# Even three-way token tiling and 32-column matmul pieces in the mixture-of-experts stage

A Trainium2 kernel in raw Bass, reviewed for correctness before it was run.

## The reference

~~~python
import jax
import jax.numpy as jnp
from jax import lax
import numpy as np
D_MODEL = 1024
BATCH = 1
SEQ = 256
DEPTH = 2
DEC_BATCH = 8
DEC_SEQ = 1
PAST_LEN = 2048
PAGE_SIZE = 128
HEAD_SIZE = 64
N_HEADS = D_MODEL // HEAD_SIZE
DECAY_LORA = 64
AAA_LORA = 64
GATE_LORA = 128
CONV_WIDTH = 31
D_FF = ((8 * D_MODEL // 3 + 127) // 128) * 128
N_EXPERTS = 8
TOP_K = 2
D_FF_EXPERT = D_FF // 2
N_RWKV = (DEPTH + 1) // 2
N_CONV = DEPTH // 2
RMS_EPS = 1e-6
LN_EPS = 1e-5
GN_EPS = 64e-5
kernel_name = "rwkv7_conformer_conv_hybrid_adaln_step"
def rms_norm(x, g):
    xf = x.astype(jnp.float32)
    y = xf * lax.rsqrt(jnp.mean(xf * xf, axis=-1, keepdims=True) + RMS_EPS)
    return (y * g.astype(jnp.float32)).astype(x.dtype)
def adaln(c, w, b, n):
    p = jax.nn.silu(c) @ w + b
    return jnp.split(p, n, axis=-1)
def modulate(h, shift, scale):
    return h * (1 + scale[:, None, :]) + shift[:, None, :]
def rwkv7_time_mix(h, shift_prev, s0, mu, w_r, w_k, w_v, w_o, w0, w1, w2, a0, a1, a2,
                   g1, g2, k_k, k_a, r_k, lnx_g, lnx_b):
    B, T, D = h.shape
    f32 = jnp.float32
    h_prev = jnp.concatenate([shift_prev[:, None, :].astype(h.dtype), h[:, :-1]], axis=1)
    xx = h_prev - h
    xr, xw, xk, xv, xa, xg = [h + xx * mu[i] for i in range(6)]
    r = xr @ w_r
    k = xk @ w_k
    v = xv @ w_v
    w_raw = (w0 + jnp.tanh(xw @ w1) @ w2).astype(f32)
    log_decay = -jnp.exp(-jax.nn.softplus(-w_raw) - 0.5)
    a = jax.nn.sigmoid((a0 + (xa @ a1) @ a2).astype(f32))
    g = jax.nn.sigmoid(xg @ g1) @ g2
    def heads(t):
        return t.astype(f32).reshape(B, T, N_HEADS, HEAD_SIZE)
    kk = heads(k * k_k)
    kk = kk / jnp.maximum(jnp.sqrt(jnp.sum(kk * kk, axis=-1, keepdims=True)), 1e-12)
    k_eff = k.astype(f32) * (1 + (a - 1) * k_a.astype(f32))
    rh, kh, vh, ah = heads(r), heads(k_eff), heads(v), heads(a)
    decay = jnp.exp(heads(log_decay))
    def tm(t):
        return jnp.swapaxes(t, 0, 1)
    def step(S, inp):
        r_t, w_t, k_t, v_t, a_t, b_t = inp
        sa = jnp.einsum('bhij,bhj->bhi', S, a_t)
        S = S * w_t[:, :, None, :] + sa[..., None] * b_t[:, :, None, :] + v_t[..., None] * k_t[:, :, None, :]
        y = jnp.einsum('bhij,bhj->bhi', S, r_t)
        return S, y
    s_final, ys = lax.scan(step, s0.astype(f32),
                           (tm(rh), tm(decay), tm(kh), tm(vh), tm(-kk), tm(kk * ah)))
    y = jnp.swapaxes(ys, 0, 1)
    mean = jnp.mean(y, axis=-1, keepdims=True)
    var = jnp.mean(jnp.square(y - mean), axis=-1, keepdims=True)
    yn = ((y - mean) * lax.rsqrt(var + GN_EPS)).reshape(B, T, D) * lnx_g.astype(f32) + lnx_b.astype(f32)
    bonus = (jnp.sum(rh * kh * r_k.astype(f32), axis=-1, keepdims=True) * vh).reshape(B, T, D)
    out = ((yn + bonus).astype(h.dtype) * g) @ w_o
    return out, h[:, -1], s_final.astype(h.dtype)
def conformer_conv(h, buf, pw1_w, pw1_b, dw_w, dw_b, ln_g, ln_b, pw2_w, pw2_b):
    D = h.shape[-1]
    u = h @ pw1_w + pw1_b
    u = u[..., :D] * jax.nn.sigmoid(u[..., D:])
    full = jnp.concatenate([buf.astype(u.dtype), u], axis=1)
    z = lax.conv_general_dilated(full, dw_w[:, None, :].astype(u.dtype), window_strides=(1,),
                                 padding='VALID', dimension_numbers=('NWC', 'WIO', 'NWC'),
                                 feature_group_count=D) + dw_b
    zf = z.astype(jnp.float32)
    mean = jnp.mean(zf, axis=-1, keepdims=True)
    var = jnp.mean(jnp.square(zf - mean), axis=-1, keepdims=True)
    zn = ((zf - mean) * lax.rsqrt(var + LN_EPS) * ln_g.astype(jnp.float32) + ln_b.astype(jnp.float32)).astype(h.dtype)
    out = jax.nn.silu(zn) @ pw2_w + pw2_b
    return out, full[:, -(CONV_WIDTH - 1):, :]
def swiglu(h, w1, w3, w2):
    return (jax.nn.silu(h @ w1) * (h @ w3)) @ w2
def moe_swiglu(h, router_w, router_b, w1, w3, w2):
    logits = (h @ router_w + router_b).astype(jnp.float32)
    top_v, top_i = lax.top_k(logits, TOP_K)
    gates = jax.nn.softmax(top_v, axis=-1)
    combine = jnp.sum(jax.nn.one_hot(top_i, N_EXPERTS, dtype=jnp.float32) * gates[..., None], axis=-2)
    y = jnp.zeros_like(h)
    for e in range(N_EXPERTS):
        y = y + combine[..., e:e + 1].astype(h.dtype) * swiglu(h, w1[e], w3[e], w2[e])
    return y
def run_trunk(x, c, wkv0, shift0, conv0, shared, rw, cv, ffn, moe, fin):
    ada_w, ada_b, norm_mix_g, norm_ffn_g = shared
    wkv_out, shift_out, conv_out = [], [], []
    for i in range(DEPTH):
        j = i // 2
        sh1, sc1, gt1, sh2, sc2, gt2 = adaln(c, ada_w[i], ada_b[i], 6)
        h = modulate(rms_norm(x, norm_mix_g[i]), sh1, sc1)
        if i % 2 == 0:
            o, last, s = rwkv7_time_mix(h, shift0[j], wkv0[j], *[p[j] for p in rw])
            shift_out.append(last)
            wkv_out.append(s)
        else:
            o, buf = conformer_conv(h, conv0[j], *[p[j] for p in cv])
            conv_out.append(buf)
        x = x + gt1[:, None, :] * o
        h = modulate(rms_norm(x, norm_ffn_g[i]), sh2, sc2)
        if i % 2 == 0:
            f = swiglu(h, *[p[j] for p in ffn])
        else:
            f = moe_swiglu(h, *[p[j] for p in moe])
        x = x + gt2[:, None, :] * f
    final_g, final_ada_w, final_ada_b = fin
    sh, sc = adaln(c, final_ada_w, final_ada_b, 2)
    y = modulate(rms_norm(x, final_g), sh, sc)
    return y, jnp.stack(wkv_out), jnp.stack(shift_out), jnp.stack(conv_out)
def setup_inputs(seed: int = 0) -> dict:
    key = jax.random.key(seed)
    keys = jax.random.split(key, 64)
    cnt = [0]
    def nxt():
        cnt[0] += 1
        return keys[cnt[0] - 1]
    def nrm(shape, scale):
        return jax.random.normal(nxt(), shape, jnp.float32) * scale
    def unif(shape, lo, hi):
        return jax.random.uniform(nxt(), shape, jnp.float32, lo, hi)
    D = D_MODEL
    dinv = D ** -0.5
    A, C = N_RWKV, N_CONV
    inp = {}
    inp['x_prompt'] = nrm((BATCH, SEQ, D), 1.0)
    inp['x_sample'] = nrm((DEC_BATCH, DEC_SEQ, D), 1.0)
    inp['state_wkv'] = nrm((A, DEC_BATCH, N_HEADS, HEAD_SIZE, HEAD_SIZE), 0.3)
    inp['state_shift'] = nrm((A, DEC_BATCH, D), 1.0)
    inp['state_conv'] = nrm((C, DEC_BATCH, CONV_WIDTH - 1, D), 0.5)
    inp['c_prompt'] = nrm((BATCH, D), 1.0)
    inp['c_sample'] = nrm((DEC_BATCH, D), 1.0)
    inp['ada_w'] = nrm((DEPTH, D, 6 * D), 0.5 * dinv)
    inp['ada_b'] = nrm((DEPTH, 6 * D), 0.02)
    inp['norm_mix_g'] = 1.0 + nrm((DEPTH, D), 0.05)
    inp['norm_ffn_g'] = 1.0 + nrm((DEPTH, D), 0.05)
    inp['rw_mu'] = unif((A, 6, D), 0.0, 1.0)
    inp['rw_wr'] = nrm((A, D, D), dinv)
    inp['rw_wk'] = nrm((A, D, D), dinv)
    inp['rw_wv'] = nrm((A, D, D), dinv)
    inp['rw_wo'] = nrm((A, D, D), dinv)
    inp['rw_w0'] = unif((A, D), -5.5, -0.5)
    inp['rw_w1'] = nrm((A, D, DECAY_LORA), dinv)
    inp['rw_w2'] = nrm((A, DECAY_LORA, D), 0.1)
    inp['rw_a0'] = nrm((A, D), 0.1)
    inp['rw_a1'] = nrm((A, D, AAA_LORA), dinv)
    inp['rw_a2'] = nrm((A, AAA_LORA, D), 0.5 * AAA_LORA ** -0.5)
    inp['rw_g1'] = nrm((A, D, GATE_LORA), dinv)
    inp['rw_g2'] = nrm((A, GATE_LORA, D), GATE_LORA ** -0.5)
    inp['rw_kk'] = 0.85 + nrm((A, D), 0.05)
    inp['rw_ka'] = 1.0 + nrm((A, D), 0.05)
    inp['rw_rk'] = nrm((A, N_HEADS, HEAD_SIZE), 0.1)
    inp['rw_lnx_g'] = 1.0 + nrm((A, D), 0.05)
    inp['rw_lnx_b'] = nrm((A, D), 0.01)
    inp['cv_pw1_w'] = nrm((C, D, 2 * D), dinv)
    inp['cv_pw1_b'] = nrm((C, 2 * D), 0.01)
    inp['cv_dw_w'] = nrm((C, CONV_WIDTH, D), CONV_WIDTH ** -0.5)
    inp['cv_dw_b'] = nrm((C, D), 0.01)
    inp['cv_ln_g'] = 1.0 + nrm((C, D), 0.05)
    inp['cv_ln_b'] = nrm((C, D), 0.01)
    inp['cv_pw2_w'] = nrm((C, D, D), dinv)
    inp['cv_pw2_b'] = nrm((C, D), 0.01)
    inp['ffn_w1'] = nrm((A, D, D_FF), dinv)
    inp['ffn_w3'] = nrm((A, D, D_FF), dinv)
    inp['ffn_w2'] = nrm((A, D_FF, D), D_FF ** -0.5)
    inp['moe_router_w'] = nrm((C, D, N_EXPERTS), dinv)
    inp['moe_router_b'] = nrm((C, N_EXPERTS), 0.01)
    inp['moe_w1'] = nrm((C, N_EXPERTS, D, D_FF_EXPERT), dinv)
    inp['moe_w3'] = nrm((C, N_EXPERTS, D, D_FF_EXPERT), dinv)
    inp['moe_w2'] = nrm((C, N_EXPERTS, D_FF_EXPERT, D), D_FF_EXPERT ** -0.5)
    inp['final_g'] = 1.0 + nrm((D,), 0.05)
    inp['final_ada_w'] = nrm((D, 2 * D), 0.5 * dinv)
    inp['final_ada_b'] = nrm((2 * D,), 0.02)
    return inp
def reference(x_prompt, x_sample, state_wkv, state_shift, state_conv, c_prompt, c_sample,
              ada_w, ada_b, norm_mix_g, norm_ffn_g,
              rw_mu, rw_wr, rw_wk, rw_wv, rw_wo, rw_w0, rw_w1, rw_w2, rw_a0, rw_a1, rw_a2,
              rw_g1, rw_g2, rw_kk, rw_ka, rw_rk, rw_lnx_g, rw_lnx_b,
              cv_pw1_w, cv_pw1_b, cv_dw_w, cv_dw_b, cv_ln_g, cv_ln_b, cv_pw2_w, cv_pw2_b,
              ffn_w1, ffn_w3, ffn_w2,
              moe_router_w, moe_router_b, moe_w1, moe_w3, moe_w2,
              final_g, final_ada_w, final_ada_b):
    shared = (ada_w, ada_b, norm_mix_g, norm_ffn_g)
    rw = (rw_mu, rw_wr, rw_wk, rw_wv, rw_wo, rw_w0, rw_w1, rw_w2, rw_a0, rw_a1, rw_a2,
          rw_g1, rw_g2, rw_kk, rw_ka, rw_rk, rw_lnx_g, rw_lnx_b)
    cv = (cv_pw1_w, cv_pw1_b, cv_dw_w, cv_dw_b, cv_ln_g, cv_ln_b, cv_pw2_w, cv_pw2_b)
    ffn = (ffn_w1, ffn_w3, ffn_w2)
    moe = (moe_router_w, moe_router_b, moe_w1, moe_w3, moe_w2)
    fin = (final_g, final_ada_w, final_ada_b)
    b = x_prompt.shape[0]
    dt = x_prompt.dtype
    zero_wkv = jnp.zeros((N_RWKV, b, N_HEADS, HEAD_SIZE, HEAD_SIZE), dt)
    zero_shift = jnp.zeros((N_RWKV, b, D_MODEL), dt)
    zero_conv = jnp.zeros((N_CONV, b, CONV_WIDTH - 1, D_MODEL), dt)
    y_prompt, wkv_prompt, shift_prompt, conv_prompt = run_trunk(
        x_prompt, c_prompt, zero_wkv, zero_shift, zero_conv, shared, rw, cv, ffn, moe, fin)
    y_sample, wkv_sample, shift_sample, conv_sample = run_trunk(
        x_sample, c_sample, state_wkv, state_shift, state_conv, shared, rw, cv, ffn, moe, fin)
    return (y_prompt, y_sample, wkv_prompt, shift_prompt, conv_prompt, wkv_sample, shift_sample, conv_sample)
_drawn_inputs = setup_inputs
def setup_inputs(seed=0):
    import zlib
    import numpy as np
    out = dict(_drawn_inputs(seed))
    spreads = {}
    factors = {'rw_lnx_g': 5.383,
     'rw_lnx_b': 23.898,
     'cv_pw1_b': 5.704,
     'cv_dw_b': 8.0,
     'cv_ln_g': 3.858,
     'cv_ln_b': 36.889,
     'cv_pw2_b': 26.127,
     'moe_router_b': 14.717,
     'norm_ffn_g': 2.705}
    for name, (base, spread) in spreads.items():
        noise = np.random.default_rng([zlib.crc32(name.encode()), seed]).standard_normal(out[name].shape)
        drawn = base * np.exp(spread * noise) if base else spread * noise
        out[name] = jnp.asarray(drawn.astype(out[name].dtype))
    for name, factor in factors.items():
        out[name] = (out[name] * factor).astype(out[name].dtype)
    return out
~~~

## The kernel before

This version passed the check below.

Parts that the change does not touch are left out, as marked.

~~~python
from contextlib import ExitStack
import concourse.bass as bass
from concourse import mybir
F32 = mybir.dt.float32
I32 = mybir.dt.int32
ALU = mybir.AluOpType
ACT = mybir.ActivationFunctionType
AX = mybir.AxisListType.X
D = 1024
NB = D // 128
SEQ = 256
NS = 8
T = SEQ + NS
NC = 1 + NS
C = 64
NCH = SEQ // C
CW = 31
TAPS = 18
NG = 1
NV = 6
NF = 22
NE = 8
FE = 11
CAP = 96
NJ = NE + (2 * T) // CAP
BIG = 4096.0
RMS_EPS, LN_EPS, GN_EPS = 1e-6, 1e-5, 64e-5
DECAY = -0.6065306597126334
PCOL, _n = {}, 0
for _name, _w in (("ada_b", 112), ("norm_mix_g", 16), ("norm_ffn_g", 16), ("mu", 48), ("w0", 8), ("a0", 8),
                  ("kk", 8), ("ka", 8), ("rk", 8), ("lnx_g", 8), ("lnx_b", 8), ("pw1_b", 16), ("dw_b", 8),
                  ("ln_g", 8), ("ln_b", 8), ("pw2_b", 8), ("final_g", 8), ("dw", NB * CW)):
    PCOL[_name] = _n
    _n += _w
NPAR = _n
SLOT = 2048
MSLOT = 3 * D
# ... lines 38 to 51 left out
def build(nc, io):
    ctx = ExitStack()
    with ctx:
        arena = ctx.enter_context(nc.sbuf_tensor("arena", [128, 53100], F32))
# ... lines 56 to 90 left out
        gain = keep(NB, NC)
        smt = keep(2, NB, NS)
        eps = keep(4)
        csil = keep(NB, NC)
# ... lines 95 to 97 left out
        tri = keep(128)
        iota_c = keep(CAP)
        iota_e = keep(NE)
        eidx = keep(16)
        shb = keep(NB, NC)
        shf = keep(NB, NS)
        rwt = keep(NB, NE)
        rbr = keep(NE)
# ... lines 106 to 124 left out
        sp0 = ck + 1024 * 19
        smp = at(sp0, 6 * NB, NS)
        sst = [at(sp0 + 384 + 512 * n, NS, C) for n in range(2)]
        sq1, sq2, sq3 = (at(sp0 + 384 + 1024 + 512 * n, NS, C) for n in range(3))
        ecl = at(sp0 + 384 + 2560, NB, NCH)
        assert sp0 + 384 + 2560 + 32 <= 53100
# ... lines 131 to 143 left out
        zz = at(cvb + NB * (SEQ + CW - 1), NB, T)
        cbuf = at(cvb + NB * (SEQ + CW - 1) + 2112, NB * NS, CW)
        cprd = at(cvb + NB * (SEQ + CW - 1) + 2112 + NB * NS * CW, NB * NS, CW)
        gtap = at(cvb + NB * (SEQ + CW - 1) + 2112 + 2 * NB * NS * CW, 2, SEQ)
        glf = at(cvb, 2, T)
        gl = at(r2e, 2, T)
        NDG = (NF * T - 2 * T) // 128
        diag = at(r2e + 2 * T, NDG, 128)
        ring3 = [at(base + MSLOT * n, MSLOT) for n in range(FE)]
        mo = base + FE * MSLOT
        htm = at(mo, 3, D)
        he = at(mo + 3072, FE, CAP)
        sel = at(mo + 3072 + 1056, 3, CAP)
        selg = at(mo + 3072 + 1056 + 288, 3, CAP)
        selt = at(mo + 3072 + 1056 + 576, T)
        yout = at(mo + 3072 + 1056 + 576 + 264, D)
        mt0 = mo + 3072 + 1056 + 576 + 264 + 1024
        lg = at(mt0, 3, NE)
        sc1 = at(mt0 + 24, 3, NE)
        sc2 = at(mt0 + 48, 3, NE)
        oh1 = at(mt0 + 72, 3, NE)
        oh2 = at(mt0 + 96, 3, NE)
# ... lines 166 to 177 left out
        mx = at(mt0 + 564, 6)
        silm = at(mt0 + 644, 2, CAP)
        assert mt0 + 644 + 192 <= 53100, mt0 + 964
        jobi = ctx.enter_context(nc.sbuf_tensor("jobi", [1, 8], I32))
        bank = [ctx.enter_context(nc.psum_tensor(f"bank{n}", [128, 512], F32)) for n in range(8)]
        SEMS = """consts masks c_in csil par_in x_in lora_in shift_in conv_in router_in ada_mm ada_row ada_tr ada_ev
# ... lines 184 to 187 left out
            tap_g tapped_g diag conv_mm conv_ev ln_mean ln_centered ln_square ln_root ln_scaled z_ready logits
            tokmajor tok_ev ranks_in ranked sel selg gath xe_ev w13 sil hev job y_ev sel_t selt_ev scat
            scat_ev curr curg x_job diff ediff joblist y_out shift_o wkv_o conv_o shb_ready table dve_chain
            pool_chain""".split()
        sems = {name: ctx.enter_context(nc.semaphore(name)) for name in SEMS}
        S = sems.__getitem__
        slot_in = [ctx.enter_context(nc.semaphore(f"slot_in{n}")) for n in range(12)]
        mslot_in = [ctx.enter_context(nc.semaphore(f"mslot_in{n}")) for n in range(FE)]
        cfull = [ctx.enter_context(nc.semaphore(f"chunk_bank_full{n}")) for n in range(4)]
        pfull = [ctx.enter_context(nc.semaphore(f"out_bank_full{n}")) for n in range(2)]
        pfree = [ctx.enter_context(nc.semaphore(f"out_bank_free{n}")) for n in range(2)]
# ... lines 199 to 213 left out
        HEAD = """M MT X- q NT q P2 P2T q SA- q QBT U2 q P4 P4T q Y- q S- q QKT q U3
# ... lines 215 to 229 left out
                    n_sb += 1
                elif nm[-1] != "-":
                    STEPS.append(("prod", c, nm))
                elif c:
                    STEPS.append(("prod", c - 1, nm[:-1]))
        for nm in "q q X q q SA q q g2 Y S q q".split():
            if nm == "q":
                ada_quarter()
            else:
                STEPS.append((nm,) if nm == "g2" else ("prod", NCH - 1, nm))
        STEPS.append(("ada", 28, 3))
        GORD = [st_[1:] for st_ in STEPS if st_[0] == "prod"]
        GK = {key: k for k, key in enumerate(GORD)}
        LAST = {"M": "P", "MT": "M64", "S": "S0"}
        def gbank(c, nm):
            k = GK[c, nm]
            return bank[2 + k % 4], k % 4, k // 4 + 1
        def gfree(c, nm):
            k = GK[c, nm] - 4
            if k < 0:
                return None
            c, nm = GORD[k]
            return "e_" + LAST.get(nm, nm), c + 1 + (nm == "S")
        PORD = []
        for nm, k in (("lw1", 1), ("la1", 1), ("lg1", 1), ("w", NB), ("a", NB), ("k", NB), ("r", 4), ("kks", NB), ("r", NB),
                      ("v", 4), ("bon", NB), ("v", NB), ("smp", 3 * NB), ("g2", NB), ("gnm", NB), ("gnb", NB), ("wo", NB),
                      ("up", NF), ("down", NB), ("pw1", NB), ("pw2", NB)):
            PORD += [(nm, n) for n in range(k) if (nm, n) not in PORD]
        PK = {key: k for k, key in enumerate(PORD)}
        def pbank(key):
            k = PK[key]
            return bank[k % 2], k % 2, k // 2 + 1
        def pwait_full(eng, key):
            eng.wait_ge(pfull[pbank(key)[1]], pbank(key)[2])
        def pwait_taken(eng, key):
            eng.wait_ge(pfree[pbank(key)[1]], pbank(key)[2])
        def consumed(eng, key):
            kind, n = key
            if kind == "ada":
                eng.wait_ge(S("ada_mm"), n + 1)
            elif kind == "rkv":
                pwait_full(eng, ("krv"[n // 4], 2 * (n % 4) + 1))
            elif kind in ("wo", "pw2"):
                pwait_full(eng, (kind, 2 * n + 1))
            elif kind == "g2":
                pwait_full(eng, ("g2", NB - 1))
            elif kind == "up":
                eng.wait_ge(S("ff_up"), n + 1)
            elif kind == "pw1":
                eng.wait_ge(S("glu_mm"), n + 1)
            elif kind == "down":
                pwait_full(eng, ("down", n // 2))
        DIAGS = sorted({CW * m for m in range(NB - NV)} | {q for q in range(NDG, CW * (NB - NV), NDG)})
        TAPS_V = []
        for n in range(NG, NV, 2):
            TAPS_V += [(n + q, w) for w in range(CW) for q in range(min(2, NV - n))]
        TAP_AT = {t: k for k, t in enumerate(TAPS_V)}
        SCAT = (6, 2, 3, 7)
        TOK = [(0, 128), (128, 256), (256, T)]
        block = ctx.enter_context(nc.Block())
        @block.sync
        def _(sp):
            sp.dma_start(csil[:, :, :], io["c"]).then_inc(S("c_in"), 16)
            for n, (key, w, s) in enumerate(plan):
                if before[n]:
                    consumed(sp, before[n])
                if n == n_first:
                    sp.wait_ge(cfull[gbank(NCH - 1, "S")[1]], gbank(NCH - 1, "S")[2])
                dst, _, _ = piece_of[key]
                src = io[key[0]] if key[0] == "g2" else io[key[0]][key[1]]
                sp.dma_start(dst, src).then_inc(slot_in[s], 16)
                if n == 1:
                    sp.dma_start(par, io["par"]).then_inc(S("par_in"), 16)
                if n == 3:
                    sp.dma_start(x[:, :, :], io["x"]).then_inc(S("x_in"), 16)
                if n == 7:
                    sp.dma_start(shf[:, :, :], io["shift"]).then_inc(S("shift_in"), 16)
                    sp.dma_start(lo1[:, :, :], io["lo1"]).then_inc(S("lora_in"), 16)
                    sp.dma_start(lo2, io["lo2"]).then_inc(S("lora_in"), 16)
                if key == ("up", 8):
                    pwait_taken(sp, ("wo", NB - 1))
                    sp.dma_start(cbuf[:, :, 0:CW - 1], io["conv"]).then_inc(S("conv_in"), 16)
                    sp.dma_start(rwt[:, :, :], io["rw"]).then_inc(S("router_in"), 16)
                    sp.dma_start(rbr[0:1, :], io["rb"]).then_inc(S("router_in"), 16)
            last = {s: key for key, w, s in plan}
            for f in range(FE):
                for s in range(12):
                    if s * SLOT < (f + 1) * MSLOT and f * MSLOT < (s + 1) * SLOT:
                        consumed(sp, last[s])
                if (f + 1) * MSLOT > 12 * SLOT:
                    pwait_full(sp, ("pw2", NB - 1))
                    sp.wait_ge(S("conv_o"), 32)
                sp.dma_start(ring3[f], io["moe"][f]).then_inc(mslot_in[f], 16)
            def stream(expert, j):
                for f in range(FE):
                    sp.wait_ge(S("job"), (j - 1) * FE + f + 1)
                    sp.dma_start(ring3[f], io["moe"][bass.ds(expert * FE + f, 1), :, :]
                                 .rearrange("a p n -> (a p) n")).then_inc(mslot_in[f], 16)
            with sp.Fori(1, NE) as j:
                stream(j, j)
            sp.wait_ge(S("joblist"), 1)
            extra = sp.value_load(jobi[0:1, 0:1], min_val=0, max_val=NJ - NE)
            with sp.If(extra > 0):
                with sp.Fori(0, extra) as m:
                    expert = sp.value_load(jobi[0:1, bass.ds(m + 1, 1)], min_val=0, max_val=NE - 1)
                    stream(expert, m + NE)
            for n in range(NB):
                sp.wait_ge(S("hadd"), 4 * NB + n + 1)
                sp.wait_ge(S("hsamp"), 5)
                sp.dma_start(io["y"][:, n, :], scr[:, n, :]).then_inc(S("y_out"), 16)
            sp.wait_ge(S("y_out"), 16 * NB)
            sp.wait_ge(S("shift_o"), 16)
            sp.wait_ge(S("wkv_o"), 16)
            sp.wait_ge(S("s_out"), 16 * NB)
            sp.wait_ge(S("conv_o"), 32)
        @block.tensor
        def _(pe):
# ... lines 347 to 446 left out
            NEED = {
# ... lines 448 to 549 left out
            hidden("pw1", lambda n: ("pw1", n), NB, "glu_gate", "glu_mm", modulated(3))
            for m in range(NB - NV):
                pwait_taken(pe, ("pw1", NV + m))
                for w in range(CW):
                    q = CW * m + w
                    if w == 0 or q in DIAGS:
                        pe.wait_ge(S("diag"), sum(d <= q for d in DIAGS))
                    ins = pe.matmul(bank[2 + m][:, 0:SEQ], diag[:, q % NDG, :], upad[:, NV + m, w:w + SEQ],
                                    start=(w == 0), stop=(w == CW - 1))
                ins.then_inc(S("conv_mm"), 1)
            pe.wait_ge(S("conv_done"), 1)
            def convolved(k):
                if k < NG:
                    pe.wait_ge(S("tap_g"), (k + 1) * CW)
                elif k < NV:
                    pe.wait_ge(S("tap"), TAP_AT[k, CW - 1] + 1)
                else:
                    pe.wait_ge(S("conv_ev"), k - NV + 1)
            channel_sum(zz, convolved, list(range(NG, NV - 2)) + list(range(NV, NB)) + list(range(NG)) + [NV - 2, NV - 1])
            channel_sum(scr, lambda k: pe.wait_ge(S("ln_square"), k + 1))
            dense("pw2", lambda m: ("pw2", m), lambda k: zz[:, k, :], ready=lambda k: pe.wait_ge(S("z_ready"), k + 1))
            channel_sum(scr, squares(4))
            pe.wait_ge(S("router_in"), 32)
            ready = modulated(4)
            pwait_taken(pe, ("pw2", NB - 1))
            pwait_taken(pe, ("pw2", NB - 2))
            for t, (a, b_) in enumerate(TOK):
                o = bank[0][0:b_ - a, 16 * t:16 * t + NE]
                for k in range(NB):
                    if t == 0:
                        ready(k)
                    pe.matmul(o, h[:, k, 1 + a:1 + b_], rwt[:, k, :], start=(k == 0), stop=False)
                ins = pe.matmul(o, ones[0:1, 0:b_ - a], rbr[0:1, :], start=False, stop=True)
            ins.then_inc(S("logits"), 1)
            for t, (a, b_) in enumerate(TOK):
                for g in range(2):
                    q = 2 * t + g
                    wait(pe, "tok_ev", q - 1)
                    for j in range(4):
                        ins = pe.transpose(bank[2 + q % 2][0:b_ - a, 128 * j:128 * j + 128],
                                           h[:, 4 * g + j, 1 + a:1 + b_], ident)
                    ins.then_inc(S("tokmajor"), 1)
            pe.wait_ge(S("ranks_in"), 1)
            for t, (a, b_) in enumerate(TOK):
                o = bank[0][0:b_ - a, 64 + 16 * t:64 + 16 * t + NE]
                for t2 in range(t):
                    pe.matmul(o, ones[:, 0:b_ - a], msk[:, t2, :], start=(t2 == 0), stop=False)
                pe.matmul(o, tri[0:b_ - a, 0:b_ - a], msk[0:b_ - a, t, :], start=(t == 0), stop=True)
            for t, (a, b_) in enumerate(TOK):
                ins = pe.matmul(bank[0][:, 128:128 + NE], ones[0:b_ - a, :], msk[0:b_ - a, t, :], start=(t == 0),
                                stop=(t == 2))
            ins.then_inc(S("ranked"), 1)
            pe.wait_ge(S("tok_ev"), 6)
            def gather(j):
                pe.wait_ge(S("sel"), j + 1)
                for g in range(2):
                    for q in range(4):
                        for t, (a, b_) in enumerate(TOK):
                            ins = pe.matmul(bank[4 + g][:, CAP * q:CAP * q + CAP],
                                            htm[0:b_ - a, t, 128 * (4 * g + q):128 * (4 * g + q) + 128],
                                            sel[0:b_ - a, t, :], start=(t == 0), stop=(t == 2))
                    ins.then_inc(S("gath"), 1)
            def down(j, f):
                pe.wait_ge(S("hev"), j * FE + f + 1)
                if f == 0:
                    wait(pe, "scat_ev", j * NB)
                for o in range(2):
                    ins = pe.matmul(bank[2 + o][0:CAP, :], he[:, f, :],
                                    ring3[f][:, 2 * D + 512 * o:2 * D + 512 * o + 512], start=(f == 0),
                                    stop=(f == FE - 1))
                ins.then_inc(S("job"), 1)
            def job(j):
                pe.wait_ge(S("xe_ev"), (j + 1) * 2)
                for f in range(FE):
                    pe.wait_ge(mslot_in[f], (j + 1) * 16)
                    w = ring3[f].rearrange("p (o k c) -> p o k c", o=3, k=NB)
                    if f >= 2:
                        pe.wait_ge(S("hev"), j * FE + f - 1)
                    for o in range(2):
                        for k in range(NB):
                            ins = pe.matmul(bank[f % 2][:, CAP * o:CAP * o + CAP], w[:, o, k, :], h[:, k, 0:CAP],
                                            start=(k == 0), stop=(k == NB - 1))
                    ins.then_inc(S("w13"), 1)
                    if f >= 1:
                        down(j, f - 1)
                down(j, FE - 1)
                gather(j + 1)
                pe.wait_ge(S("selg"), j + 1)
                wait(pe, "scat_ev", j * NB)
                for t, (a, b_) in enumerate(TOK):
                    ins = pe.transpose(bank[7][0:CAP, a:b_], selg[0:b_ - a, t, :], ident[0:b_ - a, 0:b_ - a])
                ins.then_inc(S("sel_t"), 1)
                pe.wait_ge(S("y_ev"), (j + 1) * 2)
                pe.wait_ge(S("selt_ev"), j + 1)
                for n in range(NB):
                    if n >= 4:
                        pe.wait_ge(S("scat_ev"), j * NB + n - 3)
                    pe.matmul(bank[SCAT[n % 4]][:, 0:T], yout[0:CAP, 128 * n:128 * n + 128], selt[0:CAP, :],
                              start=True, stop=True).then_inc(S("scat"), 1)
            gather(0)
            job(0)
            with pe.Fori(1, NE) as j:
                job(j)
            pe.wait_ge(S("joblist"), 1)
            extra = pe.value_load(jobi[0:1, 0:1], min_val=0, max_val=NJ - NE)
            with pe.If(extra > 0):
                with pe.Fori(NE, extra + NE) as j:
                    job(j)
            channel_sum(scr, squares(5))
        @block.scalar
        def _(act):
            A = act.activation
            def taken(key, ins):
                ins.then_inc(pfree[pbank(key)[1]], 1)
            def pcopy(key, out, func=ACT.Copy, rows=128, cols=T, **kw):
                pwait_full(act, key)
                b = pbank(key)[0]
                taken(key, A(out, b[0:rows, 0:cols], func, **kw))
            def ada(n):
                if n >= 28:
                    return
                act.wait_ge(S("ada_mm"), 2 * n + 2)
                wait(act, "ada_tr", n - 1)
                A(arow[0:NC, n % 2, :], bank[6][0:NC, :], ACT.Copy).then_inc(S("ada_row"), 1)
            def norm(i, sums, shift, dst, after=None):
                if i == 5:
                    act.wait_ge(S("x_new"), 1)
                square(after)
                root(i, sums)
                shifted(i, shift, dst)
            tables = [0]
            def table(func):
                wait(act, "table", tables[0])
                tables[0] += 1
                A(tset[:, 1:2], tset[:, 0:1], func).then_inc(S("table"), 1)
            def square(after):
                table(ACT.Sqrt)
                for k in range(NB):
                    if after:
                        pwait_taken(act, (after, k))
# ... lines 690 to 744 left out
            COPY = {"P2": pp_, "P2T": ppt, "P4": p4_, "P4T": p4t, "P8": pp_, "Btm": btm, "Ktm": ktm, "Vtm": vtm,
# ... lines 746 to 803 left out
            act.wait_ge(S("conv_o"), 32)
            for t, (a, b_) in enumerate(TOK):
                for g in range(2):
                    act.wait_ge(S("tokmajor"), 2 * t + g + 1)
                    A(htm[0:b_ - a, t, 512 * g:512 * g + 512], bank[2 + g][0:b_ - a, :], ACT.Copy)\
                        .then_inc(S("tok_ev"), 1)
            table(ACT.Exp)
            act.wait_ge(S("diff"), 1)
            A(mx[:, 3:6], mx[:, 3:6], ACT.Exp).then_inc(S("ediff"), 1)
            def gathered(j):
                for g in range(2):
                    act.wait_ge(S("gath"), j * 2 + g + 1)
                    A(h[:, 4 * g:4 * g + 4, 0:CAP], bank[4 + g][:, 0:4 * CAP].rearrange("p (a b) -> p a b", a=4),
                      ACT.Copy).then_inc(S("xe_ev"), 1)
            def job(j):
                for f in range(FE):
# ... lines 820 to 822 left out
                    else:
                        wait(act, "hev", j * FE + f - 1)
                    A(silm[:, f % 2, :], bank[f % 2][:, 0:CAP], ACT.Silu).then_inc(S("sil"), 1)
                act.wait_ge(S("job"), (j + 1) * FE)
                wait(act, "scat", j * NB)
                for o in range(2):
                    A(yout[0:CAP, 512 * o:512 * o + 512], bank[2 + o][0:CAP, :], ACT.Copy).then_inc(S("y_ev"), 1)
                gathered(j + 1)
                act.wait_ge(S("sel_t"), j + 1)
                A(selt[0:CAP, :], bank[7][0:CAP, 0:T], ACT.Copy).then_inc(S("selt_ev"), 1)
            gathered(0)
            job(0)
# ... lines 835 to 843 left out
        def _(dve):
# ... lines 845 to 849 left out
            TT, TS, STT = dve.tensor_tensor, dve.tensor_scalar, dve.scalar_tensor_tensor
# ... lines 851 to 946 left out
            link(TT(tmp[:, :, :], rt[:, :, :], ktt[:, :, :], ALU.mult))
            TT(tmp[:, :, :], tmp[:, :, :], bc(pc("rk", 0, NB), T), ALU.mult).then_inc(S("rk_prod"), 1)
            dve.wait_ge(S("expc"), 3)
            for k, v in enumerate((rt, ex, ktt, None, btt, att)):
# ... lines 951 to 965 left out
            MASK = {"M": [(p_, m_p, "P")], "MT": [(pt_, m_pt, "PT"), (m32, m_32t, "M32"), (m64, m_64t, "M64")],
                    "NT": [(nt, m_su, "NT")], "QBT": [(qbt, m_iu, "QBT")], "QKT": [(qkt, m_iu, "QKT")]}
            for step in STEPS:
                if step[0] == "ada":
                    ada(step[1])
                elif step[0] == "sample_b":
                    hp = step[1]
                    key = ("smp", 3 * hp + 2)
                    pwait_full(dve, key)
                    v = TT(sq3[:, :, :], pbank(key)[0].rearrange("p (a b) -> p a b", a=NS), mid(id64, NS), ALU.mult)
                    taken(key)(v)
                    pwait_taken(dve, key)
# ... lines 978 to 1038 left out
            pwait_taken(dve, ("down", NB - 1))
            pwait_taken(dve, ("down", NB - 2))
            norm(3, 48, 56, pc("norm_mix_g", NB, NB), lambda k: h[:, k, 1:T + 1], h[:, :, SEQ + 1:T + 1])
            dve.wait_ge(S("s_out"), 16 * NB)
            dve.wait_ge(S("wkv_o"), 16)
            dve.memset(upad[:, :, 0:CW - 1], 0.0)
            dve.wait_ge(S("conv_in"), 16)
            dwp = par[:, PCOL["dw"]:PCOL["dw"] + NB * CW].rearrange("p (n w) -> p n w", n=NB)
            taps = TAPS_V
            done = [0]
            def convolve(upto):
                for k in range(done[0], upto):
                    n, w = taps[k]
                    if w == 0:
                        pwait_taken(dve, ("pw1", n))
                        ins = TS(zz[:, n, 0:SEQ], upad[:, n, 0:SEQ], dwp[:, n, 0:1], pc("dw_b", n), ALU.mult, ALU.add)
                    else:
                        dve.wait_ge(S("tap"), TAP_AT[n, w - 1] + 1)
                        ins = STT(zz[:, n, 0:SEQ], upad[:, n, w:w + SEQ], dwp[:, n, w:w + 1], zz[:, n, 0:SEQ],
                                  ALU.mult, ALU.add)
                    ins.then_inc(S("tap"), 1)
                done[0] = upto
            for n in range(NB):
                dve.wait_ge(S("glu_gate"), n + 1)
                pwait_full(dve, ("pw1", n))
                b = pbank(("pw1", n))[0]
                STT(upad[:, n, CW - 1:CW - 1 + SEQ], b[:, 0:SEQ], pc("pw1_b", n), gl[:, n % 2, 0:SEQ], ALU.add, ALU.mult)
                taken(("pw1", n))(STT(cbuf[:, n * NS:(n + 1) * NS, CW - 1], b[:, SEQ:T], pc("pw1_b", n),
                                      gl[:, n % 2, SEQ:T], ALU.add, ALU.mult))
                there = [k for k, (m, w) in enumerate(taps) if m > n] + [len(taps)]
                convolve(max(done[0], min(there[0], TAPS * (n - NG + 1))))
            pwait_taken(dve, ("pw1", NB - 1))
            link(TT(cprd.rearrange("p (n b) w -> p n b w", n=NB), cbuf.rearrange("p (n b) w -> p n b w", n=NB),
                    dwp.unsqueeze(2).to_broadcast([128, NB, NS, CW]), ALU.mult))
            link(dve.tensor_reduce(smt[:, 0, :, :].rearrange("p a b -> p (a b)"), cprd[:, :, :], AX, ALU.add))
            TT(zz[:, :, SEQ:T], smt[:, 0, :, :], bc(pc("dw_b", 0, NB), NS), ALU.add).then_inc(S("conv_done"), 1)
            convolve(len(taps))
            dve.wait_ge(S("ln_mean"), 1)
            dve.wait_ge(S("conv_done"), 1)
            dve.wait_ge(S("tap"), len(taps))
            dve.wait_ge(S("conv_ev"), NB - NV)
            dve.wait_ge(S("tap_g"), NG * CW)
            for n in range(NB):
                TT(zz[:, n, :], zz[:, n, :], rtmp, ALU.subtract).then_inc(S("ln_centered"), 1)
            dve.wait_ge(S("ln_root"), 1)
            dve.wait_ge(S("ln_centered"), NB)
            link(dve.reciprocal(rstd, rtmp))
            for n in range(NB):
                TT(zz[:, n, :], zz[:, n, :], rstd, ALU.mult).then_inc(S("ln_scaled"), 1)
            for n in range(NB):
                pwait_full(dve, ("pw2", n))
                residual(pbank(("pw2", n))[0], n, 64, taken(("pw2", n)), bias=pc("pw2_b", n))
            pwait_taken(dve, ("pw2", NB - 1))
            pwait_taken(dve, ("pw2", NB - 2))
            norm(4, 72, 80, pc("norm_ffn_g", NB, NB), lambda k: h[:, k, 1:T + 1], h[:, :, SEQ + 1:T + 1])
            link(dve.memset(lg[:, :, :], 0.0))
            dve.wait_ge(S("logits"), 1)
            b0 = bank[0][:, 0:48].rearrange("p (t e) -> p t e", t=3)
            dve.tensor_copy(lg[:, 0:2, :], b0[:, 0:2, 0:NE])
            link(dve.tensor_copy(lg[0:NS, 2:3, :], b0[0:NS, 2:3, 0:NE]))
            def best(src, m, oh):
                link(dve.tensor_reduce(m, src[:, :, :], AX, ALU.max))
                link(TT(sc1[:, :, :], src[:, :, :], bc(m, NE), ALU.is_equal))
                link(TT(sc1[:, :, :], sc1[:, :, :], mid(iota_e, 3), ALU.mult))
                link(dve.tensor_reduce(cur[:, 0:3], sc1[:, :, :], AX, ALU.max))
                link(TT(oh[:, :, :], sc1[:, :, :], bc(cur[:, 0:3], NE), ALU.is_equal))
            best(lg, mx[:, 0:3], oh1)
            link(STT(sc2[:, :, :], oh1[:, :, :], -3e38, lg[:, :, :], ALU.mult, ALU.add))
            best(sc2, mx[:, 3:6], oh2)
            TT(msk[:, :, :], oh1[:, :, :], oh2[:, :, :], ALU.add).then_inc(S("ranks_in"), 1)
            TT(mx[:, 3:6], mx[:, 3:6], mx[:, 0:3], ALU.subtract).then_inc(S("diff"), 1)
            dve.memset(jg[:, :, :], 0.0)
            dve.memset(jr[:, :, :], -BIG)
            link(dve.memset(sc2[:, :, :], 0.0))
            dve.wait_ge(S("ranked"), 1)
            rk = bank[0][:, 64:112].rearrange("p (t e) -> p t e", t=3)
            dve.tensor_copy(sc2[:, 0:2, :], rk[:, 0:2, 0:NE])
            dve.tensor_copy(cnt, bank[0][:, 128:128 + NE])
            link(dve.tensor_copy(sc2[0:NS, 2:3, :], rk[0:NS, 2:3, 0:NE]))
            link(STT(sc1[:, :, :], sc2[:, :, :], BIG, msk[:, :, :], ALU.add, ALU.mult))
            link(TS(jr[:, :, 0:NE], sc1[:, :, :], -BIG, None, ALU.add))
            def pick(j):
                dve.tensor_copy(cur[:, 0:3].unsqueeze(2), jr[:, :, bass.ds(j, 1)]).then_inc(S("curr"), 1)
                dve.wait_ge(S("curr"), j + 1)
                for t in range(3):
                    ins = TS(sel[:, t, :], iota_c, cur[:, t:t + 1], None, ALU.is_equal)
                ins.then_inc(S("sel"), 1)
            pick(0)
            dve.wait_ge(S("ediff"), 1)
            link(TS(mx[:, 0:3], mx[:, 3:6], 1.0, None, ALU.add))
            link(dve.reciprocal(mx[:, 0:3], mx[:, 0:3]))
            link(TT(mx[:, 3:6], mx[:, 0:3], mx[:, 3:6], ALU.mult))
            link(TT(oh1[:, :, :], oh1[:, :, :], bc(mx[:, 0:3], NE), ALU.mult))
            link(TT(oh2[:, :, :], oh2[:, :, :], bc(mx[:, 3:6], NE), ALU.mult))
            link(TT(jg[:, :, 0:NE], oh1[:, :, :], oh2[:, :, :], ALU.add))
            for k in range(2):
                TS(rx[:, :, NE * k:NE * k + NE], sc1[:, :, :], -float(CAP * (k + 1)), None, ALU.add)
                dve.tensor_copy(gx[:, :, NE * k:NE * k + NE], jg[:, :, 0:NE])
                ins = TS(flg[:, NE * k:NE * k + NE], cnt, float(CAP * (k + 1)), None, ALU.is_gt)
            link(ins)
            link(dve.tensor_tensor_scan(pos, ones[:, 0:16], flg, 0.0, ALU.mult, ALU.add))
            for m in range(NJ - NE):
                link(STT(jm, pos, float(m + 1), flg, ALU.is_equal, ALU.mult))
                link(TT(jt[:, :, :], rx[:, :, :], mid(jm, 3), ALU.mult))
                link(dve.tensor_reduce(cur[:, 3:6], jt[:, :, :], AX, ALU.add))
                TS(jr[:, :, NE + m], cur[:, 3:6], -BIG, None, ALU.add)
                link(TT(jt[:, :, :], gx[:, :, :], mid(jm, 3), ALU.mult))
                dve.tensor_reduce(jg[:, :, NE + m], jt[:, :, :], AX, ALU.add)
                link(TT(jm, jm, eidx, ALU.mult))
                link(dve.tensor_reduce(jobf[:, m + 1:m + 2], jm, AX, ALU.add))
            link(dve.tensor_copy(jobf[:, 0:1], pos[:, 15:16]))
            dve.tensor_copy(jobi[0:1, 0:NJ - NE + 1], jobf[0:1, 0:NJ - NE + 1]).then_inc(S("joblist"), 1)
            dve.wait_ge(S("joblist"), 1)
            def job(j):
                dve.tensor_copy(cur[:, 3:6].unsqueeze(2), jg[:, :, bass.ds(j, 1)]).then_inc(S("curg"), 1)
                dve.wait_ge(S("curg"), j + 1)
                wait(dve, "sel_t", j)
                for t in range(3):
                    ins = TS(selg[:, t, :], iota_c, cur[:, t:t + 1], cur[:, 3 + t:4 + t], ALU.is_equal, ALU.mult)
                ins.then_inc(S("selg"), 1)
                dve.wait_ge(S("gath"), 2 * j + 2)
                dve.wait_ge(S("selg"), j + 1)
                pick(j + 1)
                for f in range(FE):
                    dve.wait_ge(S("sil"), j * FE + f + 1)
                    TT(he[:, f, :], bank[f % 2][:, CAP:2 * CAP], silm[:, f % 2, :], ALU.mult).then_inc(S("hev"), 1)
                for n in range(NB):
                    dve.wait_ge(S("scat"), j * NB + n + 1)
                    b = bank[SCAT[n % 4]]
                    STT(x[:, n, 0:SEQ], b[:, 0:SEQ], mod[:, 88 + n, 0:1], x[:, n, 0:SEQ], ALU.mult, ALU.add)
                    TT(smt[:, 0, n, :], b[:, SEQ:T], mod[:, 88 + n, 1:NC], ALU.mult).then_inc(S("scat_ev"), 1)
                dve.wait_ge(S("scat_ev"), j * NB + NB)
                TT(x[:, :, SEQ:T], smt[:, 0, :, :], x[:, :, SEQ:T], ALU.add).then_inc(S("x_job"), 1)
                dve.wait_ge(S("x_job"), j + 1)
            job(0)
            with dve.Fori(1, NE) as j:
                job(j)
# ... lines 1176 to 1182 left out
        def _(pool):
# ... lines 1184 to 1188 left out
            AS = pool.affine_select
# ... lines 1190 to 1225 left out
            link(ins)
            pool.iota(iota_c, pattern=[[1, CAP]], base=0, channel_multiplier=0, allow_small_or_imprecise_dtypes=True)
            pool.iota(iota_e, pattern=[[-1, NE]], base=NE, channel_multiplier=0, allow_small_or_imprecise_dtypes=True)
            pool.iota(eidx, pattern=[[0, 2], [1, NE]], base=0, channel_multiplier=0,
# ... lines 1230 to 1233 left out
            def vec(k, hp):
                return smp[:, k * NB + hp, :].unsqueeze(2).to_broadcast([128, NS, C])
            def load(hp):
                if hp >= 2:
                    pool.wait_ge(S("s_out"), 16 * (hp - 1))
                pool.dma_start(sst[hp % 2][:, :, :], io["state"][hp]).then_inc(S("s_in"), 16)
            def terms(hp):
# ... lines 1241 to 1244 left out
                TTp(sq1[:, :, :], s[:, :, :], vec(4, hp), ALU.mult).then_inc(S("s_terms"), 1)
                TTp(sq2[:, :, :], id64.unsqueeze(1).to_broadcast([128, NS, C]), vec(3, hp), ALU.mult)\
                    .then_inc(S("s_terms"), 1)
            load(0)
# ... lines 1249 to 1314 left out
def _layout(np, a):
# ... lines 1316 to 1343 left out
    arr["shift"] = feat(f["state_shift"][0])
    arr["conv"] = f["state_conv"][0].reshape(NS, CW - 1, NB, 128).transpose(3, 2, 0, 1).reshape(128, NB * NS, CW - 1)
    arr["state"] = f["state_wkv"][0].reshape(NS, NB, 2, C, C).transpose(1, 2, 4, 0, 3).reshape(NB, 128, NS, C)
    return {k: np.ascontiguousarray(v) for k, v in arr.items()}
_OUTS = {"y": (128, NB, T), "shift_out": (128, NB, NC), "wkv_out": (128, NB, C), "state_out": (NB, 128, NS, C),
         "convp": (128, NB, CW - 1), "convs": (128, NB * NS, CW - 1)}
def kernel(**inputs):
    import numpy as np
# ... lines 1352 to 1355 left out
    io = {k: nc.dram_tensor("in_" + k, a.shape, mybir.dt.from_np(a.dtype), kind="ExternalInput").ap()
          for k, a in arrays.items()}
    io.update({k: nc.dram_tensor("out_" + k, s, F32, kind="ExternalOutput").ap() for k, s in _OUTS.items()})
# ... lines 1359 to 1363 left out
    wkv = r["wkv_out"].reshape(2, C, NB, C).transpose(2, 0, 3, 1).reshape(1, 1, 2 * NB, C, C)
    wkv_s = r["state_out"].reshape(NB, 2, C, NS, C).transpose(3, 0, 1, 4, 2).reshape(1, NS, 2 * NB, C, C)
    cp = r["convp"].transpose(2, 1, 0).reshape(1, 1, CW - 1, D)
    cs = r["convs"].reshape(128, NB, NS, CW - 1).transpose(2, 3, 1, 0).reshape(1, NS, CW - 1, D)
    out = (y[None, :SEQ], y[SEQ:, None], wkv, sh[None, :1], cp, wkv_s, sh[None, 1:], cs)
    return tuple(np.ascontiguousarray(v) for v in out)
~~~

## The change

The 264 tokens are split into three equal tiles of 88 instead of 128, 128 and 8, so that logits and ranks each leave PSUM in a single copy over one partition range. The gather matmuls and the expert up-projections are cut into four pieces of 32 stationary columns. Each piece writes its own 32-partition strip of the bank, so that the four can use separate column groups of the PE array.

~~~diff
--- before.py
+++ after.py
@@ -284,9 +284,9 @@
         for n in range(NG, NV, 2):
             TAPS_V += [(n + q, w) for w in range(CW) for q in range(min(2, NV - n))]
         TAP_AT = {t: k for k, t in enumerate(TAPS_V)}
         SCAT = (6, 2, 3, 7)
-        TOK = [(0, 128), (128, 256), (256, T)]
+        TOK = [(t * (T // 3), (t + 1) * (T // 3)) for t in range(3)]
         block = ctx.enter_context(nc.Block())
         @block.sync
         def _(sp):
             sp.dma_start(csil[:, :, :], io["c"]).then_inc(S("c_in"), 16)
@@ -604,11 +604,13 @@
                 pe.wait_ge(S("sel"), j + 1)
                 for g in range(2):
                     for q in range(4):
                         for t, (a, b_) in enumerate(TOK):
-                            ins = pe.matmul(bank[4 + g][:, CAP * q:CAP * q + CAP],
-                                            htm[0:b_ - a, t, 128 * (4 * g + q):128 * (4 * g + q) + 128],
-                                            sel[0:b_ - a, t, :], start=(t == 0), stop=(t == 2))
+                            for c in range(0, 128, 32):
+                                d = 128 * (4 * g + q) + c
+                                ins = pe.matmul(bank[4 + g][c:c + 32, CAP * q:CAP * q + CAP],
+                                                htm[0:b_ - a, t, d:d + 32], sel[0:b_ - a, t, :],
+                                                start=(t == 0), stop=(t == 2))
                     ins.then_inc(S("gath"), 1)
             def down(j, f):
                 pe.wait_ge(S("hev"), j * FE + f + 1)
                 if f == 0:
@@ -626,10 +628,11 @@
                     if f >= 2:
                         pe.wait_ge(S("hev"), j * FE + f - 1)
                     for o in range(2):
                         for k in range(NB):
-                            ins = pe.matmul(bank[f % 2][:, CAP * o:CAP * o + CAP], w[:, o, k, :], h[:, k, 0:CAP],
-                                            start=(k == 0), stop=(k == NB - 1))
+                            for c in range(0, 128, 32):
+                                ins = pe.matmul(bank[f % 2][c:c + 32, CAP * o:CAP * o + CAP], w[:, o, k, c:c + 32],
+                                                h[:, k, 0:CAP], start=(k == 0), stop=(k == NB - 1))
                     ins.then_inc(S("w13"), 1)
                     if f >= 1:
                         down(j, f - 1)
                 down(j, FE - 1)
@@ -1093,10 +1096,9 @@
             norm(4, 72, 80, pc("norm_ffn_g", NB, NB), lambda k: h[:, k, 1:T + 1], h[:, :, SEQ + 1:T + 1])
             link(dve.memset(lg[:, :, :], 0.0))
             dve.wait_ge(S("logits"), 1)
             b0 = bank[0][:, 0:48].rearrange("p (t e) -> p t e", t=3)
-            dve.tensor_copy(lg[:, 0:2, :], b0[:, 0:2, 0:NE])
-            link(dve.tensor_copy(lg[0:NS, 2:3, :], b0[0:NS, 2:3, 0:NE]))
+            link(dve.tensor_copy(lg[0:T // 3, :, :], b0[0:T // 3, :, 0:NE]))
             def best(src, m, oh):
                 link(dve.tensor_reduce(m, src[:, :, :], AX, ALU.max))
                 link(TT(sc1[:, :, :], src[:, :, :], bc(m, NE), ALU.is_equal))
                 link(TT(sc1[:, :, :], sc1[:, :, :], mid(iota_e, 3), ALU.mult))
@@ -1111,11 +1113,10 @@
             dve.memset(jr[:, :, :], -BIG)
             link(dve.memset(sc2[:, :, :], 0.0))
             dve.wait_ge(S("ranked"), 1)
             rk = bank[0][:, 64:112].rearrange("p (t e) -> p t e", t=3)
-            dve.tensor_copy(sc2[:, 0:2, :], rk[:, 0:2, 0:NE])
             dve.tensor_copy(cnt, bank[0][:, 128:128 + NE])
-            link(dve.tensor_copy(sc2[0:NS, 2:3, :], rk[0:NS, 2:3, 0:NE]))
+            link(dve.tensor_copy(sc2[0:T // 3, :, :], rk[0:T // 3, :, 0:NE]))
             link(STT(sc1[:, :, :], sc2[:, :, :], BIG, msk[:, :, :], ALU.add, ALU.mult))
             link(TS(jr[:, :, 0:NE], sc1[:, :, :], -BIG, None, ALU.add))
             def pick(j):
                 dve.tensor_copy(cur[:, 0:3].unsqueeze(2), jr[:, :, bass.ds(j, 1)]).then_inc(S("curr"), 1)
~~~

## The check

The check is the build for the chip, then a run in the instruction-level simulator with its race detector on. The run must end, and the outputs must be finite and agree with the reference within bounds. The ways it can end:

A. it passes
B. a data race: two accesses to the same memory (SBUF, PSUM or DRAM) that nothing orders, a PSUM bank conflict among them
C. a semaphore race: a wait that different increments can meet, or an increment or clear that is not ordered with a wait and can change what the wait sees
D. deadlock or hang: instructions wait on each other for ever, whether the build finds the cycle, the simulator stops, or the run times out
E. NaN or inf turns up in an output or on the way
F. wrong values: finite, but they differ from the reference by more than the check allows
G. a read of memory that was never written or still holds another tile's data, or an access out of bounds
H. the build refuses the kernel: no space, an operand or instruction that the hardware rules do not allow, or a check of the builder such as low-precision accumulation
I. the chip stops the program with an error

## The review, before the run

**Column pieces, PSUM bits.** In `gather` the order is q, t, c, with `start=(t == 0)`. Four starts therefore land in one bank before any accumulation, at partitions 0, 32, 64 and 96. The Trainium skill's PSUM page says a start clears bits over the bank times the quadrants written, and that groups in different quadrants are independent. Each `[c:c + 32]` strip is exactly one quadrant, so t=1 and t=2 still add. The next q clears only finished columns. The `w13` loop over k and c has the same shape. Safe.

**Column pieces, legality.** The output starts at 0/32/64/96 with M=32, and K is 88 or 128 from partition 0. The Trainium skill's TensorE page allows these column positions. A stricter builder rule for partition 96 is the remaining risk here.

**Semaphores.** `gath` still gets one increment per g, on the piece with q=3, t=2, c=96. `w13` still gets one per f. PE matmuls finish in program order, so the last piece covers the other three. The waits `j * 2 + g + 1` and `2 * j + 2` are unchanged. No count moved.

**Indices.** 264 = 3 × 88, so TOK is (0,88), (88,176), (176,264). Token-major transposes write `bank[2 + q % 2][0:88, ...]`, and `htm[0:88, t, ...]` is filled for every t. `gather` reads only those rows. `selg[0:88]` transposes into columns a:b_ of bank 7, which covers 0:264. No unwritten byte is read.

**Evacuation.** `b0[0:88, :, 0:8]` and `rk[0:88, :, 0:8]` are fully written by the three groups. `lg` and `sc2` are memset to zero over all partitions under `link` first. The new copies are linked too, so there is no race.

**Padding rows of `msk`.** This place deserves the least trust. Rows 88..127 of `lg` are now zero for all three tiles. Before, only tile 2 had padding rows.

On a zero row, `best(lg, ...)` finds max 0 and eight ties. `iota_e` is 8..1, so the largest product is 8 and `oh1` marks expert 0. Then `sc2` is -3e38 for expert 0 and 0 elsewhere, so `oh2` marks expert 1. `TT(msk[:, :, :], oh1[:, :, :], oh2[:, :, :], ALU.add)` thus leaves ones for experts 0 and 1 in 40 padding rows of each tile. No shown line masks them.

The rank prefix is unchanged: `pe.matmul(o, ones[:, 0:b_ - a], msk[:, t2, :], start=(t2 == 0), stop=False)`. It contracts all 128 partitions of each earlier tile. That was right while tiles 0 and 1 were full. Tile 2, the only padded one, never appears as `t2`.

Now ranks in experts 0 and 1 rise by 40 for tile 1 and by 80 for tile 2. The `tri[0:b_ - a, ...]` matmul and the count matmul use only rows 0:88, so `cnt` stays right.

With 528 assignments over 8 experts, the mean is 66 per expert and about 22 per tile. Expert 0 in tile 2 should have ranks near 44..65 and gets about 124..145. `sel` compares ranks with `iota_c` 0..95, so these tokens match no slot. An extra job is made only where `cnt` exceeds 96, which is improbable for both experts.

Tokens 176..263 routed to expert 0 or 1, samples included, therefore lose that expert's contribution. Tile 1 mostly gets harmless gaps, at about 62..83. The lost terms are gated expert outputs of ordinary size, so `y` is finite and visibly off. Contracting `ones[0:88, ...]` with `msk[0:88, t2, :]` would have closed this.

**Padding elsewhere.** Padding rows of `jr` and `sel` are nonzero, but `gather` and the `selg` transpose slice 0:88. Safe.

**Numerics otherwise.** Each output element has the same products; only the token grouping of the sums changes.

Chances: A 4%, B 2%, C 1%, D 1%, E 1%, F 81%, G 1%, H 8%, I 1%.

Forecast: F

## The result

The version gave wrong values.

~~~text
output 0 (1, 256, 1024): relative error 1.596e-01 (under 2e-2 is asked for); farthest at (0, 171, 993): -0.8567765355110168 for -7.537231922149658
output 1 (8, 1, 1024): relative error 3.490e-01 (under 2e-2 is asked for); farthest at (6, 0, 733): -0.6868603229522705 for -7.931808948516846
output 2 (1, 1, 16, 64, 64): relative error 7.049e-06 (under 2e-2 is asked for); farthest at (0, 0, 11, 8, 19): 15.906654357910156 for 15.906851768493652
output 3 (1, 1, 1024): relative error 3.378e-06 (under 2e-2 is asked for); farthest at (0, 0, 349): -4.082342624664307 for -4.082356929779053
output 4 (1, 1, 30, 1024): relative error 5.292e-06 (under 2e-2 is asked for); farthest at (0, 0, 17, 910): -2.5247538089752197 for -2.524778366088867
output 5 (1, 8, 16, 64, 64): relative error 1.798e-06 (under 2e-2 is asked for); farthest at (0, 2, 2, 39, 50): -5.350770950317383 for -5.350790977478027
output 6 (1, 8, 1024): relative error 1.541e-06 (under 2e-2 is asked for); farthest at (0, 2, 269): 4.737667083740234 for 4.7376813888549805
output 7 (1, 8, 30, 1024): relative error 4.684e-07 (under 2e-2 is asked for); farthest at (0, 7, 29, 291): 1.5720795392990112 for 1.5720709562301636
~~~

## The repair

A later version passed the same check. Against the failing version:

~~~diff
--- before.py
+++ after.py
@@ -587,19 +587,19 @@
                     wait(pe, "tok_ev", q - 1)
                     for j in range(4):
                         ins = pe.transpose(bank[2 + q % 2][0:b_ - a, 128 * j:128 * j + 128],
                                            h[:, 4 * g + j, 1 + a:1 + b_], ident)
                     ins.then_inc(S("tokmajor"), 1)
             pe.wait_ge(S("ranks_in"), 1)
             for t, (a, b_) in enumerate(TOK):
                 o = bank[0][0:b_ - a, 64 + 16 * t:64 + 16 * t + NE]
                 for t2 in range(t):
-                    pe.matmul(o, ones[:, 0:b_ - a], msk[:, t2, :], start=(t2 == 0), stop=False)
+                    pe.matmul(o, ones[0:T // 3, 0:b_ - a], msk[0:T // 3, t2, :], start=(t2 == 0), stop=False)
                 pe.matmul(o, tri[0:b_ - a, 0:b_ - a], msk[0:b_ - a, t, :], start=(t == 0), stop=True)
             for t, (a, b_) in enumerate(TOK):
                 ins = pe.matmul(bank[0][:, 128:128 + NE], ones[0:b_ - a, :], msk[0:b_ - a, t, :], start=(t == 0),
                                 stop=(t == 2))
             ins.then_inc(S("ranked"), 1)
             pe.wait_ge(S("tok_ev"), 6)
             def gather(j):
                 pe.wait_ge(S("sel"), j + 1)
                 for g in range(2):
~~~

## Why

**The fault.** The change sets `TOK = [(t * (T // 3), (t + 1) * (T // 3)) for t in range(3)]`, three tiles of 88 tokens. It leaves the rank prefix as it was: `pe.matmul(o, ones[:, 0:b_ - a], msk[:, t2, :], start=(t2 == 0), stop=False)`. That line contracts all 128 partitions of each earlier tile. Before, t2 was only 0 or 1, and both tiles held 128 tokens. Now each earlier tile has 40 rows, 88 to 127, that hold no token.

Those rows of `msk` are not zero. `lg` is memset to 0.0 and only rows `0:T // 3` are overwritten.

- On a zero row the first `best` finds eight ties. `iota_e` holds 8 down to 1, the largest product is 8, and `oh1` marks expert 0.
- `sc2` becomes -3e38 for expert 0 and 0 elsewhere. The second `best` then marks expert 1.
- `msk` is `oh1` plus `oh2`, so each padding row counts once for expert 0 and once for expert 1.

Ranks for experts 0 and 1 are therefore 40 too high in tile 1 and 80 too high in tile 2. Tile 0 is right.

`pick` compares ranks with `iota_c`, 0 to 95. A token whose shifted rank is 96 or more matches no slot of the expert's first job. The count matmul contracts only `msk[0:b_ - a, t, :]`, so `cnt` stays true, and `flg` asks for an extra job only when the true count exceeds 96 (or 192). Without such a job the token is left out of both `sel` and `selg`, and its gated expert output is never added to `x`. Shifted ranks that still fit a slot do no harm: they stay distinct, and `selg` scatters by the same ranks.

**The message.** Only outputs 0 and 1, the two `y` tensors, are off. Outputs 2 to 7 are taken before this stage and agree to 7.049e-06 or better. Output 1 is worse, 3.490e-01 against 1.596e-01. All eight samples are tokens 256 to 263, in tile 2 with the shift of 80, while 88 prompt tokens sit in the unharmed tile 0. The farthest prompt element is token 171, row 83 of tile 1. With a shift of 40 it misses the first job if 56 or more real tokens of that expert come before it.

**The repair.** It changes one line, to `ones[0:T // 3, 0:b_ - a], msk[0:T // 3, t2, :]`. The prefix now sums exactly the 88 rows that hold tokens, so the ranks are right. This is a cure: the values themselves become correct, and that version passed the check. The padding rows of `msk` still hold ones, but no matmul on `msk` reads them any more.

**Not involved.** The 32-column pieces in `gather` and in the up-projection, and the merged copies into `lg` and `sc2`, are all still in the passing version.

**Not settled.** The true load of experts 0 and 1, which tokens were dropped, and whether an extra job ran are not shown.

## On a chip

Yes, a chip would give the same kind of wrong values with no error raised. This rests on the code, and on the Trainium skill's TensorE page, by which a matmul computes `lhsT.T @ rhs`: the sum runs over every row handed to it, so the extra 40 or 80 come from arithmetic and not from a checker's rule. No chip run is shown.

## The review in hindsight

The review was right in cause and letter. The deciding step was to follow a zero row of `lg` through `best` to ones in `msk`, and then to set `ones[:, 0:b_ - a]` beside the count matmul's `msk[0:b_ - a, t, :]`. Its suggested fix is the repair in substance.

One step was too narrow. It wrote that tile 1 "mostly gets harmless gaps, at about 62..83" and placed the loss at tokens 176..263. That assumed an even 22 tokens per tile and expert. The farthest prompt element is token 171, in tile 1.

The code sets no such bound. Tile 1 loses a token once 56 real tokens of the expert precede it while `cnt` stays at 96 or below. All prompt tokens also share one adaLN shift and one router bias, which can push load toward some experts. An average could make a loss in tile 2 likely; it could not clear tile 1.

## What to carry to other kernels

When a tile's row count drops below 128, look for every matmul that still contracts all partitions, and check what the unused rows hold by then. A memset to zero upstream need not keep them zero in later buffers: here an argmax with a tie rule turned zero rows into votes for experts 0 and 1. Compare sibling reductions over the same buffer; if one slices its rows and another does not, check whether the full-width one relied on the old tile being full, as it did here.
